# A change to a kernel

A Trainium2 kernel in Tile. Each change is traced through the code before it is run; then its result is given, and at the end why.

## The inputs

From the reference program:

~~~python
D_MODEL = 1024
BATCH = 1
SEQ = 128
DEPTH = 4
DEC_BATCH = 1
DEC_SEQ = 512
PAST_LEN = 128
GRID_W = 64
N_MIXERS = 4
N_DA = (DEPTH + 3) // 4
N_NA = (DEPTH + 2) // 4
N_GQ = (DEPTH + 1) // 4
N_HY = DEPTH // 4
Q_BLOCK = 128
D_FF = 4 * D_MODEL
DA_DH = 64
DA_HEADS = D_MODEL // (2 * DA_DH)
NA_DH = 64
NA_HEADS = D_MODEL // NA_DH
NA_WIN_ROWS = 8
NA_WIN_COLS = 16
GQ_DH = 64
GQ_HEADS = D_MODEL // GQ_DH
GQ_KV_HEADS = 4
GQ_GROUP = GQ_HEADS // GQ_KV_HEADS
HY_ORDER = 2
HY_SHORT = 3
HY_BANDS = 16
HY_EMB = 1 + 2 * HY_BANDS
HY_FFN = 64
HY_DECAY_MIN = 3.07
HY_DECAY_MAX = 15.35
ROPE_BASE = 10000.0
LN_EPS = 1e-5
RMS_EPS = 1e-6
DN_ALPHA = (2 * DEPTH) ** 0.25
DN_BETA = (8 * DEPTH) ** -0.25
NEG_INF = -1e30
kernel_name = "hybrid_diffusion_trunk_step"
_first_inputs = setup_inputs
_narrow_inputs = setup_inputs
~~~

The reference program's inputs, by name, type and shape:

~~~text
x_prompt: float32 [1, 128, 1024]
x_sample: float32 [1, 512, 1024]
c: float32 [1, 1024]
cache_da_k: float32 [1, 1, 128, 8, 128]
cache_da_v: float32 [1, 1, 128, 8, 128]
cache_na_k: float32 [1, 1, 128, 16, 64]
cache_na_v: float32 [1, 1, 128, 16, 64]
cache_gq_k: float32 [1, 1, 128, 4, 64]
cache_gq_v: float32 [1, 1, 128, 4, 64]
c_ctx: float32 [1024]
ada_w: float32 [4, 1024, 6144]
ada_b: float32 [4, 6144]
ln_g: float32 [4, 2, 1024]
ln_b: float32 [4, 2, 1024]
mlp_w1: float32 [4, 1024, 4096]
mlp_w2: float32 [4, 4096, 1024]
da_w_qkv: float32 [1, 1024, 3072]
da_w_o: float32 [1, 1024, 1024]
da_lambda: float32 [1, 4, 64]
da_subln_g: float32 [1, 128]
na_w_qkv: float32 [1, 1024, 3072]
na_w_o: float32 [1, 1024, 1024]
na_rel_bias: float32 [1, 16, 15, 31]
gq_w_qkv: float32 [1, 1024, 1536]
gq_w_o: float32 [1, 1024, 1024]
gq_q_norm: float32 [1, 64]
gq_k_norm: float32 [1, 64]
hy_w_in: float32 [1, 1024, 3072]
hy_short_w: float32 [1, 3, 3072]
hy_short_b: float32 [1, 3072]
hy_ffn_w1: float32 [1, 33, 64]
hy_ffn_b1: float32 [1, 64]
hy_ffn_w2: float32 [1, 64, 64]
hy_ffn_b2: float32 [1, 64]
hy_ffn_freq: float32 [1, 64]
hy_ffn_w3: float32 [1, 64, 4096]
hy_log_decay: float32 [1, 4096]
hy_filter_bias: float32 [1, 2, 1024]
hy_w_o: float32 [1, 1024, 1024]
~~~

## The kernel

This version passes the check below. Parts that the changes do not touch are left out, as marked.

~~~python
import math
from contextlib import ExitStack
import numpy as np
import concourse.bass as bass
import concourse.tile as tile
from concourse import mybir
from concourse._compat import with_exitstack
F32 = mybir.dt.float32
F32R = mybir.dt.float32r
AF = mybir.ActivationFunctionType
ALU = mybir.AluOpType
AX = mybir.AxisListType
PSUM = bass.MemoryType.PSUM
P = 128
D = 1024
KD = D // P
CTX = 128
LAT = 512
TOK = CTX + LAT
NT = TOK // P
HALF = TOK // 2
DFF = 4096
GRID_W = 64
ROWS = LAT // GRID_W
# ... lines 25 to 31 left out
LSZ = KD * TOK
# ... lines 33 to 40 left out
def pair_dims():
    lo = np.concatenate([np.arange(0, 16), np.arange(32, 48)])
    return lo, lo + 16
def pair_cols(base_a, base_b):
    lo, hi = pair_dims()
# ... lines 46 to 55 left out
def rope_angles():
# ... lines 57 to 60 left out
    col = (t % GRID_W).astype(np.float32)[None, :] * inv[:, None]
    return np.concatenate([row, col], 0).astype(np.float32)
def shape_constants():
# ... lines 64 to 74 left out
    head = (np.arange(P) // 32) % 2
    c["hmask"] = np.stack([np.where(head == 0, 0.125, 0.0), np.where(head == 1, 0.125, 0.0)], 1).astype(np.float32)
    c["hones"] = (head[:, None] == head[None, :]).astype(np.float32)
    qc = np.arange(P) // ROWS
    masks = []
    for b, lo in ((0, 0), (1, -8), (3, -16)):
        kc = lo + np.arange(2 * P) // ROWS
# ... lines 82 to 93 left out
    pos = np.zeros((P, NT), np.float32)
# ... lines 95 to 109 left out
def hy_times():
    e, cp, r = np.meshgrid(np.arange(2), np.arange(GRID_W // 2), np.arange(ROWS), indexing="ij")
    return (r * GRID_W + 2 * cp + e).reshape(4, P)
def dft_tables(t):
# ... lines 114 to 116 left out
    fwd = np.stack([np.cos(arg), np.sin(arg)], 2)
# ... lines 118 to 126 left out
def prepare(inp):
# ... lines 128 to 141 left out
    for nm, wq, cf in (("da", g["da_w_qkv"][0], da_cols), ("na", g["na_w_qkv"][0], na_cols)):
# ... lines 143 to 148 left out
    for nm, wo in (("da", g["da_w_o"][0]), ("na", g["na_w_o"][0]), ("gq", g["gq_w_o"][0]), ("hy", g["hy_w_o"][0])):
# ... lines 150 to 156 left out
    for nm in ("da", "na", "gq"):
# ... lines 158 to 160 left out
    kc = np.arange(3 * P) // ROWS - 16
    rk = np.arange(3 * P) % ROWS
    qc, rq = np.arange(P) // ROWS, np.arange(P) % ROWS
# ... lines 164 to 166 left out
    both = pair_cols(0, 64) % 64
# ... lines 168 to 183 left out
def finish(r):
    y = r["y"]
    out = [y[:CTX][None], y[CTX:][lat_inverse()][None]]
    for nm, cf, n in (("da", da_cols, 8), ("na", na_cols, 8), ("gq", lambda i: pair_cols(128 * i, 128 * i + 64), 2)):
        k = np.empty((P, n * P), np.float32)
        for j in range(n):
            k[:, cf(j)] = r[nm + "_ks"][j].T
        shp = {"da": (1, 1, P, 8, 128), "na": (1, 1, P, 16, 64), "gq": (1, 1, P, 4, 64)}[nm]
        out.append(k.reshape(shp))
        out.append(r[nm + "_vs"].reshape(shp))
    return tuple(out)
class Trunk:
    HL = 5
    RAW = 3
    NS = 16
    def __init__(self, ctx, tc, a, outs, layers):
        self.ctx, self.tc, self.nc, self.a, self.o, self.layers = ctx, tc, tc.nc, a, outs, layers
        e = ctx.enter_context
        self.base = e(tc.tile_pool(name="base", bufs=1))
        self.psum = e(tc.tile_pool(name="psum", bufs=1, space=PSUM))
        self.dram = e(tc.tile_pool(name="dram", bufs=1, space=bass.MemoryType.DRAM))
# ... lines 205 to 209 left out
        self.pending = None
        self.tn = 0
    def L(self, dt, name):
        return self.base.tile([P, LSZ], dt, tag="L", bufs=5, name=name)
    def S(self, dt, name, n=640):
        self.tn += 1
        return self.base.tile([P, n], dt, tag="S", bufs=self.NS, name=f"{name}{self.tn}")
    def small(self, n, name):
        self.tn += 1
        return self.base.tile([P, n], F32, tag="small", bufs=12, name=f"{name}{self.tn}")
    def scratch(self, n, name, bufs=2):
        self.tn += 1
        return self.scr.tile([P, n], F32, tag=name, bufs=bufs, name=f"{name}{self.tn}")
    def b1(self, shape, name):
        self.tn += 1
        return self.psum.tile(shape, F32, tag="b1", bufs=4, name=f"{name}{self.tn}")
    def b2(self, shape, name):
        self.tn += 1
        return self.psum.tile(shape, F32, tag="b2", bufs=2, name=f"{name}{self.tn}")
    def weight_order(self):
        out = []
        for l in self.layers:
            if l in (0, 1):
                nm = "da" if l == 0 else "na"
# ... lines 234 to 237 left out
            elif l == 2:
                nm = "gq"
                out += [("gq_v", 0), ("gq_v", 1)] + [("gq_qk", i) for i in range(10)]
            else:
                nm = "hy"
# ... lines 243 to 276 left out
    def mm3(self, ps, w, x, start, stop):
        mm = self.nc.tensor.matmul
        mm(ps, w[0], x[0], start=start, stop=False)
        mm(ps, w[0], x[1], start=False, stop=False)
        mm(ps, w[1], x[0], start=False, stop=stop)
# ... lines 282 to 288 left out
    def setup(self):
# ... lines 290 to 307 left out
        self.gs = b.tile([P, KD, 2], F32, name="gs")
        self.bs = b.tile([P, KD, 2], F32, name="bs")
# ... lines 310 to 320 left out
    def ada_gen(self, l, ahead):
        nc = self.nc
        steps = 3 * (KD + 1)
        bufs = [self.ada_load(l, i) for i in range(ahead)]
        ps = None
        for step in range(steps):
# ... lines 327 to 338 left out
            if k == KD:
                row = self.S(F32, "adarow", 512)
                nc.scalar.copy(row, ps)
                pt = self.b1([P, 4, P], "adat")
# ... lines 343 to 355 left out
            yield
    def load_gates(self, l, which):
        self.gate = []
        for s in range(2):
            for h in range(2):
                t = self.S(F32, "gate", 512)
                self.nc.sync.dma_start(t, self.gate_d[l, which, s:s + 1, h * 512:(h + 1) * 512].to_broadcast([P, 512]))
                self.gate.append(t)
    def load_ln(self, l, j, last=False):
        self.lng, self.lnb = [], []
        for h in range(2):
            for nm, dst in (("ln_g", self.lng), ("ln_b", self.lnb)):
                t = self.S(F32, nm, 512)
                self.nc.sync.dma_start(t, self.a[nm][l, j:j + 1, h * 512:(h + 1) * 512].to_broadcast([P, 512]))
                if not last:
                    self.nc.gpsimd.tensor_scalar(out=t, in0=t, scalar1=ALPHA, scalar2=None, op0=ALU.mult)
                dst.append(t)
    def residual(self, ps, t, q):
# ... lines 374 to 383 stand in the diff
        sc, sh = self.modt[ln % 2][:, base + 1], self.modt[ln % 2][:, base]
        g = self.lnt[:, l, j, 0, :].unsqueeze(2).to_broadcast([P, KD, 2])
        b = self.lnt[:, l, j, 1, :].unsqueeze(2).to_broadcast([P, KD, 2])
        nc.vector.scalar_tensor_tensor(out=self.gs, in0=sc, scalar=1.0, in1=g, op0=ALU.add, op1=ALU.mult)
        nc.vector.scalar_tensor_tensor(out=self.bs, in0=sc, scalar=1.0, in1=b, op0=ALU.add, op1=ALU.mult)
        nc.vector.tensor_add(self.bs, self.bs, sh)
    def new_h(self):
        self.hh = self.L(F32R, f"hh{self.tn}").rearrange("p (k t) -> p k t", k=KD)
        self.hl = self.L(F32R, f"hl_{self.tn}").rearrange("p (k t) -> p k t", k=KD)
    def ln_norm(self, t):
        nc = self.nc
        r = self.r[:, t]
        st = self.small(12, "st").rearrange("p (a b) -> p a b", a=2)
        for h in range(2):
            nc.vector.bn_stats(st[:, h], r[:, h * 512:(h + 1) * 512])
        mv = self.small(2, "mv")
        nc.vector.bn_aggr(mv, st)
        rs = self.small(2, "rs")
        nc.scalar.activation(rs[:, 0:1], mv[:, 1:2], AF.Sqrt, bias=self.eps[:, 0:1], scale=1.0)
# ... lines 403 to 409 stand in the diff
        pss = [self.b1([P, 4, P], "lnt") for _ in range(2)]
# ... lines 411 to 427 stand in the diff
            r = self.r[:, t, h * 512:(h + 1) * 512]
            nc.vector.tensor_mul(r, r, self.lng[h])
            nc.vector.tensor_add(r, r, self.lnb[h])
        nc.sync.dma_start(self.o["y"][t * P:(t + 1) * P, :], self.r[:, t])
    def flush(self):
        p, self.pending = self.pending, None
        if p:
            p()
    def sublayer_end(self, l, j, group, last=False):
        if not last:
            self.modulation(l, j)
# ... lines 439 to 452 stand in the diff
            ps = self.b1([P, 256], "wo")
            c = slice(t * P, (t + 1) * P)
            for kh in range(2):
                u = units[q, kh]
                for kk in range(4):
                    k = 4 * kh + kk
                    f = slice(kk * 256, (kk + 1) * 256)
                    self.mm3(ps, (oth[:, k, c], otl[:, k, c]), (u[:, 0, f], u[:, 1, f]), k == 0, k == KD - 1)
            self.residual(ps, t, q)
        split(0)
        self.load_gates(l, 0)
        for q in range(2):
            for kh in range(2):
                units[q, kh] = self.wget((nm + "_o", 2 * q + kh))
            for t in range(NT):
                if q == 0 and t + 1 < NT:
                    split(t + 1)
                group(t, q)
        self.load_ln(l, 0)
        for q in (2, 3):
            for kh in range(2):
                units[q, kh] = self.wget((nm + "_o", 2 * q + kh), ahead=1)
        self.sublayer_end(l, 0, lambda t, i: group(t, 2 + i))
    def mlp(self, l, nxt, last):
        nc = self.nc
        ada = self.ada_gen(nxt, 1) if nxt is not None else iter(())
        ff = {}
        done = [0, 0]
        def ada_step():
            done[0] += 1
            while done[1] < 27 * done[0] / 58:
                done[1] += 1
                next(ada, None)
        def evac(u, half_ps, f):
# ... lines 487 to 489 left out
            hi, lo = ff[u // 4][:, 0, u % 4], ff[u // 4][:, 1, u % 4]
# ... lines 491 to 499 left out
        def w1_first(u0):
            ts = [self.wget(("w1", l, u0))]
            pss = [self.b2([P, 2, 512], "w1")]
# ... lines 503 to 515 left out
        def w2_group(u, ch, q, t):
            ps = self.b1([P, 256], "w2")
            c = slice(t * P, (t + 1) * P)
            for kk in range(4):
                f = slice(kk * 256, (kk + 1) * 256)
                self.mm3(ps, (ff[ch][:, 0, kk, c], ff[ch][:, 1, kk, c]), (u[:, 0, f], u[:, 1, f]), kk == 0, kk == 3)
            self.residual(ps, t, q)
        for ch in range(8):
            ff[ch] = self.L(F32R, f"ff{ch}").rearrange("p (a f t) -> p a f t", a=2, f=4)
            if ch == 0:
                w1_first(0)
                rest = (2, 3)
                self.load_gates(l, 1)
            else:
                rest = range(4)
            for f in rest:
                w1_unit(4 * ch + f)
                ada_step()
            if ch == 0:
                continue
            for q in range(4):
                u = self.wget(("w2", l, 4 * (ch - 1) + q))
                for t in range(NT):
                    w2_group(u, ch - 1, q, t)
                ada_step()
        for _ in ada:
            pass
        self.load_ln(l, 1, last)
        units = [self.wget(("w2", l, 28 + q), ahead=1) for q in range(4)]
        def close(t, i):
            for q in (2 * i, 2 * i + 1):
                w2_group(units[q], 7, q, t)
        self.sublayer_end(l, 1, close, last)
    def v_gen(self, nm, gr, vv, chunks, state):
# ... lines 550 to 556 stand in the diff
            for k in range(KD):
                u, kk = us[k // 4], k % 4
                f = slice(kk * 256, (kk + 1) * 256)
                self.mm3(ps, (self.hh[:, k, c], self.hl[:, k, c]), (u[:, 0, f], u[:, 1, f]), k == 0, k == KD - 1)
                if k == 3:
                    yield 1310
            nc.scalar.copy(vv[:, chunks[t], :], ps)
            yield 1310
        nc.sync.dma_start(self.o[nm + "_vs"][:, gr * 256:(gr + 1) * 256], vv[:, chunks[0], :])
    def project(self, nm, i, x):
        t = self.wget((nm + "_qk", i))
        for half in range(2):
            ps = self.b1([P, HALF], "qk")
            yield from self.half_a(ps, t, half)
            self.nc.scalar.copy(x[:, half * HALF:(half + 1) * HALF], ps)
    def rope(self, x, cs):
        nc = self.nc
        sw = self.S(F32, "sw")
        nc.scalar.copy(sw[0:64], x[64:128])
        nc.scalar.copy(sw[64:128], x[0:64])
# ... lines 577 to 590 stand in the diff
            pads.append((hi, lo))
        return pads, cp
    def split(self, hi, lo, x):
        self.nc.scalar.copy(hi, x)
        self.nc.vector.tensor_sub(lo, x, hi.bitcast(F32))
    def softmax_stats(self, ps, m):
        self.nc.vector.tensor_reduce(m, ps, axis=AX.XY, op=ALU.max, negate=True)
    def transposed(self, pr, n):
# ... lines 599 to 601 left out
        while done < n:
            c = min(3, n - done)
            ps = self.b1([P, 3 * P], "ptp")
# ... lines 605 to 607 left out
            if c == 3:
                nc.scalar.copy(dst, ps[:, :c * P])
# ... lines 610 to 613 left out
    def run_units(self, units):
        st = {}
        n = len(units)
        feed = lambda: None
        for s in range(n + 3):
            opening = None
            if s < n:
                unit, opening, feed = units[s]
                if opening:
# ... lines 623 to 632 left out
    def o_split(self, o, gain=None, norm=None):
# ... lines 634 to 636 left out
        def split(t):
            if norm is not None:
                ov = o[:, t].rearrange("p (h d) -> p h d", h=8)
                nc.gpsimd.tensor_mul(ov, ov, norm[:, t].unsqueeze(2).to_broadcast([P, 8, P]))
            c = slice(t * P, (t + 1) * P)
            ps = self.b2([P, KD, P], "ot")
            for k in range(KD):
                nc.tensor.transpose(ps[:, k], o[:, t, k * P:(k + 1) * P], self.ident)
            hi, lo = oth[:, :, c], otl[:, :, c]
            if gain is None:
                nc.scalar.copy(hi, ps)
                nc.vector.tensor_sub(lo, ps, hi.bitcast(F32))
            else:
                nc.scalar.activation(hi, ps, AF.Copy, scale=gain)
                nc.vector.scalar_tensor_tensor(out=lo, in0=ps, scalar=gain, in1=hi.bitcast(F32), op0=ALU.mult, op1=ALU.subtract)
        return oth, otl, split
    def mixer_attn(self, l):
        nc, tc, a = self.nc, self.tc, self.a
        da = l == 0
        nm = "da" if da else "na"
        with tc.tile_pool(name=f"at{l}", bufs=1) as scr:
            self.scr = scr
            o = self.L(F32, f"o{l}").rearrange("p (t f) -> p t f", t=NT)
            vv = self.L(F32, f"vv{l}").rearrange("p (a c f) -> p a c f", a=2, c=10)
            def v_of(j):
                return vv[:, (j // 2) % 2]
            if da:
                cs = scr.tile([P, 2, TOK], F32, name="rope")
                nc.sync.dma_start(cs, a["rope"])
                ss = scr.tile([P, NT, 8], F32, name="ss")
                neglam = self.lam(scr)
                sub = scr.tile([P, 1], F32, name="sub")
                nc.sync.dma_start(sub, a["da_sub"])
                nc.vector.tensor_scalar(out=sub, in0=sub, scalar1=1.0 - LAM_INIT, scalar2=None, op0=ALU.mult)
                chunks = (0, 1, 2, 3, 4)
                cch = 5
            else:
                msk = scr.tile([P, 3, 256], F32, name="msk")
# ... lines 675 to 680 stand in the diff
                if j % 2 == 0:
                    v = vv[:, gr % 2]
                    nc.sync.dma_start(v[:, cch, :], a[nm + "_cv"][:, gr * 256:(gr + 1) * 256])
                    yield from self.v_gen(nm, gr, v, chunks, nm + "_vs")
                    if not da:
                        nc.sync.dma_start(v[0:64, 6:10, :], v[64:128, 1:5, :])
                        nc.sync.dma_start(v[64:128, 6:10, :], v[0:64, 2:6, :])
                q = self.S(F32, "q32")
                yield from self.project(nm, 2 * j, q)
                if da:
                    self.rope(q, cs)
                k = self.S(F32, "k32")
                ck = self.scratch(P, "ck")
                nc.sync.dma_start(ck, a[nm + "_ck"][j])
                yield from self.project(nm, 2 * j + 1, k)
                nc.sync.dma_start(self.o[nm + "_ks"][j], k[:, 0:CTX])
                if da:
                    self.rope(k, cs)
                heads[j] = {"q": q, "k": k, "ck": ck}
            def opening(j):
                for _ in preps[j]:
                    pass
                h = heads[j]
                k = h["k"]
                h["pads"], h["cp"] = self.q_pads(h["q"])
                h["kc"] = self.scratch(P, "kc")
                nc.vector.tensor_copy(h["kc"], k[:, 0:CTX])
                h["kh"], h["kl"] = self.S(F32R, "kh"), self.S(F32R, "kl")
                if da:
                    parts = ((0, LAT, k[:, CTX:]), (LAT, TOK, h["ck"]))
                else:
                    parts = ((0, 256, k[:, CTX:CTX + 256]), (256, 384, h["ck"]), (384, 640, k[:, CTX + 256:]))
                for c0, c1, src in parts:
                    self.split(h["kh"][:, c0:c1], h["kl"][:, c0:c1], src)
# ... lines 715 to 724 stand in the diff
                            break
                        debt[0] -= c
                if da:
                    us = [DaUnit(self, heads, v_of(j), o, j, i, neglam, ss) for i in range(4)]
                else:
                    us = [NaUnit(self, heads, v_of(j), o, j, h, i, msk) for h in range(2) for i in range(4)]
                cu = CtxUnit(self, heads, v_of(j)[:, 0], o, j, neglam if da else None, ss if da else None)
                us = us[:1] + [cu] + us[1:]
                for n, u in enumerate(us):
                    stream.append((u, (lambda j=j: opening(j)) if n == 0 else None, feed))
            self.run_units(stream)
            if da:
                nc.scalar.activation(ss, ss, AF.Sqrt, bias=self.eps[:, 1:2], scale=1.0 / 128)
                nc.vector.reciprocal(ss, ss)
            self.out_proj(l, nm, *(self.o_split(o, sub, ss) if da else self.o_split(o)))
    def lam(self, scr):
        nc = self.nc
        t = self.S(F32, "lamp", 256).rearrange("p (a b) -> p a b", a=4)
        nc.sync.dma_start(t.rearrange("p a b -> p (a b)"), self.a["da_lam"].to_broadcast([P, 256]))
        pr = self.S(F32, "lampr", 128).rearrange("p (a b) -> p a b", a=2)
        for i in range(2):
            nc.vector.tensor_mul(pr[:, i], t[:, 2 * i], t[:, 2 * i + 1])
        s = scr.tile([P, 2], F32, name="lams")
        nc.vector.tensor_reduce(s, pr, axis=AX.X, op=ALU.add)
        nc.scalar.activation(s, s, AF.Exp)
        out = scr.tile([P, 1], F32, name="neglam")
# ... lines 751 to 756 stand in the diff
        add = eng.tensor_add
        if i == 0:
            add(bm[:, 0:256], st[:, 128:384], msk[:, 0])
            eng.memset(bm[:, 256:384], 0.0)
        elif i == 1:
            add(bm[:, 0:192], st[:, 64:256], msk[:, 1, 0:192])
            eng.memset(bm[:, 192:320], 0.0)
            add(bm[:, 320:384], st[:, 256:320], msk[:, 1, 192:256])
        elif i == 2:
            add(bm[:, 0:64], st[:, 64:128], msk[:, 1, 0:64])
            eng.memset(bm[:, 64:192], 0.0)
            add(bm[:, 192:384], st[:, 128:320], msk[:, 1, 64:256])
        else:
            eng.memset(bm[:, 0:128], 0.0)
            add(bm[:, 128:384], st[:, 0:256], msk[:, 2])
        return bm
    def mixer_gq(self, l):
        nc, tc, a = self.nc, self.tc, self.a
        with tc.tile_pool(name=f"at{l}", bufs=1) as scr:
            self.scr = scr
            o = self.L(F32, f"o{l}").rearrange("p (t f) -> p t f", t=NT)
            vx = scr.tile([P, 6, 256], F32, name="gqv")
            hon = scr.tile([P, P], F32, name="hones")
            nc.sync.dma_start(hon, a["hones"])
            gg = scr.tile([P, 4], F32, name="gqg")
            nc.sync.dma_start(gg, a["gq_g"])
            cs = [self.S(F32, "rope") for _ in range(2)]
# ... lines 784 to 786 left out
            for _ in self.v_gen("gq", 0, vx, (0, 1, 2, 3, 4), "gq_vs"):
                pass
            qa = self.L(F32, "qall").rearrange("p (k t) -> p k t", k=KD)
# ... lines 790 to 797 left out
            late = []
            def tail(i, x, sq):
# ... lines 800 to 803 left out
                nc.scalar.activation(rs.rearrange("p (a b) -> p a b", a=2), ps[:, :, :HALF], AF.Sqrt, bias=self.eps[:, 1:2], scale=1.0 / 64)
# ... lines 805 to 807 left out
                nc.scalar.copy(sw[0:64], x[64:128])
                nc.scalar.copy(sw[64:128], x[0:64])
# ... lines 810 to 812 left out
                if i >= 2:
                    nc.vector.tensor_mul(qa[:, i - 2], x, rs)
# ... lines 815 to 817 left out
                kcs[i] = scr.tile([P, P], F32, name=f"kc{i}")
                nc.vector.tensor_copy(kcs[i], x[:, 0:CTX])
                ck = self.scratch(P, "ck")
                nc.sync.dma_start(ck, a["gq_ck"][i])
                kh, kl = self.S(F32R, "kh"), self.S(F32R, "kl")
                self.split(kh[:, 0:LAT], kl[:, 0:LAT], x[:, CTX:])
                self.split(kh[:, LAT:], kl[:, LAT:], ck)
                kk[i] = (kh, kl)
            for i in range(10):
                x = self.S(F32, "x32")
                sq = self.S(F32, "sq")
                for _ in self.project("gq", i, x):
                    pass
                nc.scalar.activation(sq, x, AF.Square)
                late.append((i, x, sq))
                if len(late) > 1:
# ... lines 834 to 841 stand in the diff
                us = [GqUnit(self, heads, vx, o, j, h, i) for h in range(2) for i in range(4)]
# ... lines 843 to 854 stand in the diff
            n = int(np.prod(src.shape[1:]))
            flat = src.rearrange("p a b c -> p (a b c)") if len(src.shape) == 4 else (
                src.rearrange("p a b -> p (a b)") if len(src.shape) == 3 else src.rearrange("p a b c d -> p (a b c d)"))
            for c in range(0, n, 512):
                w = min(512, n - c)
                t = self.S(F32, "dftin", 512)
                nc.sync.dma_start(t[:, :w], flat[:, c:c + w])
                self.split(hi[:, at + c:at + c + w], lo[:, at + c:at + c + w], t[:, :w])
            out[nm] = (hi[:, at:at + n], lo[:, at:at + n])
            at += n
        return out
    def sine(self, x):
        nc = self.nc
        self.tn += 1
# ... lines 869 to 874 left out
        nc.vector.tensor_scalar(out=v, in0=x, scalar1=1.0 / TWO_PI, scalar2=None, op0=ALU.mult)
        nc.vector.tensor_scalar(out=v, in0=v, scalar1=magic, scalar2=None, op0=ALU.add)
        nc.vector.tensor_scalar(out=v, in0=v, scalar1=-magic, scalar2=None, op0=ALU.add)
        for c in (c1, c2, c3):
            nc.vector.scalar_tensor_tensor(out=x, in0=v, scalar=-c, in1=x, op0=ALU.mult, op1=ALU.add)
        nc.vector.tensor_scalar(out=x, in0=x, scalar1=3.1415925, scalar2=-3.1415925, op0=ALU.min, op1=ALU.max)
        nc.scalar.activation(x, x, AF.Sin)
    def hy_filters(self, feed):
        nc, a = self.nc, self.a
        self.h_d = self.dram.tile([2, 4, 2, P, 4, 256], F32, name="h_d")
        self.hc_d = self.dram.tile([2, 4, P, 2, 256], F32, name="hc_d")
        tabs = self.dft_load(("hyfwd", "hyfwdc"))
        fwd = [t.rearrange("p (a b c) -> p a b c", a=4, b=2) for t in tabs["hyfwd"]]
        fwc = [t.rearrange("p (a b) -> p a b", a=2) for t in tabs["hyfwdc"]]
        with self.tc.tile_pool(name="hyf", bufs=1) as scr:
            hid = scr.tile([P, TOK], F32, name="hid")
            nc.vector.memset(hid, 0.0)
            pos = scr.tile([P, NT], F32, name="hypos")
            nc.sync.dma_start(pos, a["hypos"])
            hb = scr.tile([64, 3], F32, name="hyb")
            nc.sync.dma_start(hb, a["hy_b"])
            w12 = scr.tile([P, 2, 64], F32, name="hyw12")
# ... lines 897 to 902 left out
            for i in range(2):
                ps = self.b2([P, 2, 512], "hid")
                for h in range(2):
                    nc.tensor.matmul(ps[0:64, h, :HALF], w12[:, i], x[:, h * HALF:(h + 1) * HALF], start=True, stop=True)
                nc.vector.tensor_scalar(out=hid[0:64].rearrange("p (a b) -> p a b", a=2), in0=ps[0:64, :, :HALF], scalar1=hb[:, i:i + 1], scalar2=hb[:, 2:3], op0=ALU.add, op1=ALU.mult)
                self.sine(hid[0:64])
                x = hid
                feed()
            ha, hb2 = self.S(F32R, "ha"), self.S(F32R, "hb")
# ... lines 912 to 982 stand in the diff
            for ct in range(2):
                t = self.wget(("hy_in", self.wi_hy), ahead=1)
                self.wi_hy += 1
                u = self.S(F32, "u")
                for half in range(2):
                    if half and self.pending:
                        self.flush()
                    ps = self.b1([P, HALF], "hyin")
                    yield from self.half_a(ps, t, half)
                    nc.scalar.copy(u[:, half * HALF:(half + 1) * HALF], ps)
# ... lines 993 to 995 left out
    def hy_conv(self, x, u, w):
        nc = self.nc
        w0, w1, w2, b = (w[:, i:i + 1] for i in range(4))
        def acc(dst, src, wt):
            nc.vector.scalar_tensor_tensor(out=dst, in0=src, scalar=wt, in1=dst, op0=ALU.mult, op1=ALU.add)
        ul = u[:, CTX:].rearrange("p (c e r) -> p e c r", e=2, r=ROWS)
        xl = x[:, CTX:].rearrange("p (e c r) -> p e c r", e=2, r=ROWS)
        for e in range(2):
            nc.scalar.activation(xl[:, e], ul[:, e], AF.Identity, bias=b, scale=w1)
        nc.scalar.activation(x[:, 0:CTX], u[:, 0:CTX], AF.Identity, bias=b, scale=w1)
# ... lines 1006 to 1014 left out
    def hy_order(self, gr, o, zin, gates, natural, tabs, work, feed):
        nc = self.nc
        fwd, inv, fwc, ivc = tabs
        hs = self.base.tile([P, 2, 1024], F32, tag="hl", bufs=self.HL, name=f"hs{self.tn}")
        nc.sync.dma_start(hs, self.h_d[o, gr].rearrange("k p j c -> p k (j c)"))
        hs = hs.rearrange("p k (q s c) -> p k q s c", q=2, s=2)
# ... lines 1021 to 1037 left out
        py = [self.b1([P, 2, 256], "py") for _ in range(2)]
# ... lines 1039 to 1044 left out
        for kt in range(2):
            kc = slice(kt * P, kt * P + P)
# ... lines 1047 to 1082 left out
        ps = self.b1([P, 2, 256], "zfc")
# ... lines 1084 to 1101 left out
    def mixer_hy(self, l):
        nc, a = self.nc, self.a
        with self.tc.tile_pool(name=f"hy{l}", bufs=1) as scr:
# ... lines 1105 to 1118 left out
            fwd = [t.rearrange("p (a b c) -> p a b c", a=4, b=2) for t in tb["hyfwd"]]
            inv = [t.rearrange("p (a b c d) -> p a b c d", a=2, b=2, c=2) for t in tb["hyinv"]]
            fwc = [t.rearrange("p (a b) -> p a b", a=2) for t in tb["hyfwdc"]]
# ... lines 1122 to 1126 left out
            debt = [0.0]
            for g in range(4):
                for o in range(2):
                    stop = (g, 2) if o == 0 else (g + 1, 0)
                    def feed(ns):
                        debt[0] += ns
                        while debt[0] > 0 and stop + (1,) not in xs:
                            c = next(gen, None)
                            if c is None:
                                break
                            debt[0] -= c
# ... lines 1138 to 1155 left out
    def start(self):
# ... lines 1157 to 1159 left out
        bufs = self.L(F32, "adaw0")
# ... lines 1161 to 1168 left out
        for _ in ada:
# ... lines 1170 to 1182 left out
    def run(self):
        tc = self.tc
        self.start()
        for n, l in enumerate(self.layers):
# ... lines 1187 to 1193 left out
            with tc.tile_pool(name=f"mlp{l}", bufs=1) as scr:
# ... lines 1195 to 1197 left out
class Unit:
    def score_mm(self, ps, q, kh, kl, cols):
        mm = self.k.nc.tensor.matmul
        qh, ql = q
# ... lines 1202 to 1204 left out
class GqUnit(Unit):
    def __init__(self, k, heads, v, o, j, h, i):
# ... lines 1207 to 1209 left out
        self.vcol = slice(kv * 64, kv * 64 + 64)
        self.head = gq_heads(j)[h]
    def scores(self):
        k, hd = self.k, self.heads[self.j]
        ps = k.b2([P, 2, 512], "s")
        self.score_mm(ps, hd["pads"][self.h], hd["kh"], hd["kl"], FULL)
        m = k.small(2, "m")
        k.softmax_stats(ps[:, :, :HALF], m[:, 0:1])
        e = k.S(F32, "e")
        k.nc.scalar.activation(e.rearrange("p (a b) -> p a b", a=2), ps[:, :, :HALF], AF.Exp, bias=m[:, 0:1], scale=1.0, accum_out=m[:, 1:2])
# ... lines 1220 to 1223 left out
    def values(self, st):
        pt, m = st
        k, nc = self.k, self.k.nc
        ps = k.b1([P, 64], "pv")
        for c in range(5):
            nc.tensor.matmul(ps, pt[:, c * P:(c + 1) * P], self.v[:, 1 + c, self.vcol], start=c == 0, stop=c == 4)
        r = k.small(2, "ri")
        nc.vector.reciprocal(r[:, 0:1], m[:, 1:2])
        nc.vector.tensor_scalar(out=self.o[:, 1 + self.i, self.head * 64:self.head * 64 + 64], in0=ps, scalar1=r[:, 0:1], scalar2=None, op0=ALU.mult)
FULL = [((slice(None), h, slice(0, HALF)), slice(h * HALF, (h + 1) * HALF)) for h in range(2)]
class NaUnit(Unit):
    START = (0, 64, 192, 256)
    CHUNK = (1, 6, 7, 3)
    def __init__(self, k, heads, v, o, j, h, i, msk):
        self.k, self.heads, self.v, self.o, self.j, self.h, self.i, self.msk = k, heads, v, o, j, h, i, msk
        self.qs = slice(i * P, (i + 1) * P)
        self.head = 2 * j + h
# ... lines 1241 to 1250 stand in the diff
        m = k.small(4, "m")
        e = k.S(F32, "e", 384)
        nc.vector.tensor_tensor_reduce(out=e, in0=ps[:, 0, 0:384], in1=bm, op0=ALU.add, op1=ALU.max, scale=1.0, scalar=-3.0e38, accum_out=m[:, 2:3])
        nc.vector.tensor_scalar(out=m[:, 0:1], in0=m[:, 2:3], scalar1=-1.0, scalar2=None, op0=ALU.mult)
        nc.scalar.activation(e, e, AF.Exp, bias=m[:, 0:1], scale=1.0, accum_out=m[:, 1:2])
        return e, m
# ... lines 1257 to 1259 left out
    def values(self, st):
        pt, m = st
        k, nc = self.k, self.k.nc
        ps = k.b1([P, 64], "pv")
        for c in range(3):
            nc.tensor.matmul(ps, pt[:, c * P:(c + 1) * P], self.v[:, self.CHUNK[self.i] + c, self.vcol], start=c == 0, stop=c == 2)
        r = k.small(2, "ri")
        nc.vector.reciprocal(r[:, 0:1], m[:, 1:2])
        nc.vector.tensor_scalar(out=self.o[:, 1 + self.i, self.head * 64:self.head * 64 + 64], in0=ps, scalar1=r[:, 0:1], scalar2=None, op0=ALU.mult)
def da_combine(nc, e0, e1, m, neglam):
    nc.vector.reciprocal(m[:, 4:6], m[:, 2:4])
    nc.vector.tensor_mul(m[:, 5:6], m[:, 5:6], neglam)
    nc.vector.tensor_scalar(out=e1, in0=e1, scalar1=m[:, 5:6], scalar2=None, op0=ALU.mult)
# ... lines 1273 to 1279 stand in the diff
        self.k, self.heads, self.v, self.o, self.j, self.i, self.neglam, self.ss = k, heads, v, o, j, i, neglam, ss
        self.qs = slice(i * P, (i + 1) * P)
        self.vcol = slice((j % 2) * P, (j % 2) * P + P)
    def scores(self):
        k, nc, hd = self.k, self.k.nc, self.heads[self.j]
        m = k.small(6, "m")
        es = []
        for h in range(2):
            ps = k.b2([P, 2, 512], "s")
            self.score_mm(ps, hd["pads"][h], hd["kh"], hd["kl"], FULL)
            k.softmax_stats(ps[:, :, :HALF], m[:, h:h + 1])
            e = k.S(F32, "e")
            nc.scalar.activation(e.rearrange("p (a b) -> p a b", a=2), ps[:, :, :HALF], AF.Exp, bias=m[:, h:h + 1], scale=1.0, accum_out=m[:, 2 + h:3 + h])
            es.append(e)
# ... lines 1294 to 1297 left out
    def values(self, pt):
        k, nc = self.k, self.k.nc
        ps = k.b1([P, P], "pv")
# ... lines 1301 to 1303 left out
class CtxUnit(Unit):
    def __init__(self, k, heads, v, o, j, neglam, ss, gq=False):
        self.k, self.heads, self.v, self.o, self.j, self.neglam, self.ss, self.gq = k, heads, v, o, j, neglam, ss, gq
    def scores(self):
        k, nc, hd = self.k, self.k.nc, self.heads[self.j]
        ps = k.b1([P, 2, P], "sc")
        for h in range(2):
            nc.tensor.matmul(ps[:, h], hd["cp"][:, h], hd["kc"], start=True, stop=True)
# ... lines 1312 to 1325 left out
    def values(self, st):
# ... lines 1327 to 1333 left out
        ps = k.b1([P, 2, 64], "pv")
        for h in range(2):
            if self.gq:
                head, vc = gq_heads(j)[h], (2 * (j // 4) + h) * 64
            else:
                head, vc = 2 * j + h, ((2 * j + h) % 4) * 64
# ... lines 1340 to 1357 left out
~~~

## The check

Each version is built for the chip and then run in the instruction-level simulator with its race detector on. The run must end, and the outputs must be finite and agree with the reference within bounds. A version can fail by a data race, a semaphore race, a deadlock, NaN or inf, wrong values, a read of memory that it has not written, or a refusal by the build. The simulator fills memory that was never written with NaN and refuses most reads of bytes that still belong to an earlier tile. Tile gives a tile its slot at its first write; tiles of one tag take their slots in the order in which the code first writes them, while other ready work may be reordered; a deadlock over slots is found when the kernel is built.

## Change 1, to the kernel above

~~~diff
--- before.py
+++ after.py
@@ -374,10 +374,10 @@
         nc = self.nc
         s = 0 if t == 0 else 1
         self.tn += 1
-        tmp = self.base.tile([P, 256], F32, tag="gtmp", bufs=2, name=f"gtmp{self.tn}")
+        tmp = self.base.tile([P, 256], F32, tag="gtmp", bufs=3, name=f"gtmp{self.tn}")
         nc.vector.tensor_mul(tmp, ps, self.gate[2 * s + q // 2][:, (q % 2) * 256:(q % 2) * 256 + 256])
         rv = self.r[:, t, q * 256:(q + 1) * 256]
-        nc.vector.tensor_add(rv, rv, tmp)
+        nc.gpsimd.tensor_add(rv, rv, tmp)
     def modulation(self, l, j):
         nc = self.nc
         ln, base = (l, 2) if j == 0 else (l + 1, 0)
@@ -403,7 +403,7 @@
         nc.vector.reciprocal(rs[:, 0:1], rs[:, 0:1])
         nc.vector.scalar_tensor_tensor(out=rs[:, 1:2], in0=mv[:, 0:1], scalar=-1.0, in1=rs[:, 0:1], op0=ALU.mult, op1=ALU.mult)
         nc.scalar.activation(r, r, AF.Identity, bias=rs[:, 1:2], scale=rs[:, 0:1])
-    def ln_out(self, t):
+    def ln_out(self, t, between=None):
         nc = self.nc
         s = 0 if t == 0 else 1
         c = slice(t * P, (t + 1) * P)
@@ -411,17 +411,25 @@
         for k in range(KD):
             nc.tensor.transpose(pss[k // 4][:, k % 4], self.r[:, t, k * P:(k + 1) * P], self.ident)
         for h in range(2):
+            if h and between:
+                between()
             x = self.S(F32, "h32", 512).rearrange("p (a b) -> p a b", a=4)
             for i in range(4):
                 k = 4 * h + i
-                nc.scalar.activation(x[:, i], pss[h][:, i], AF.Identity, bias=self.bs[:, k, s:s + 1], scale=self.gs[:, k, s:s + 1])
+                b, g = self.bs[:, k, s:s + 1], self.gs[:, k, s:s + 1]
+                if i < 3:
+                    nc.scalar.activation(x[:, i], pss[h][:, i], AF.Identity, bias=b, scale=g)
+                else:
+                    nc.vector.tensor_scalar(out=x[:, i], in0=pss[h][:, i], scalar1=g, scalar2=b, op0=ALU.mult, op1=ALU.add)
             f = slice(4 * h, 4 * h + 4)
             nc.scalar.copy(self.hh[:, f, c], x)
             nc.vector.tensor_sub(self.hl[:, f, c], x, self.hh[:, f, c].bitcast(F32))
-        for h in range(2):
-            r = self.r[:, t, h * 512:(h + 1) * 512]
-            nc.gpsimd.tensor_mul(r, r, self.lng[h])
-            nc.gpsimd.tensor_add(r, r, self.lnb[h])
+    def ln_residual(self):
+        for t in range(NT):
+            for h in range(2):
+                r = self.r[:, t, h * 512:(h + 1) * 512]
+                self.nc.gpsimd.tensor_mul(r, r, self.lng[h])
+                self.nc.gpsimd.tensor_add(r, r, self.lnb[h])
     def ln_final(self, t):
         nc = self.nc
         for h in range(2):
@@ -439,14 +447,18 @@
             self.new_h()
         for t in range(NT):
             group(t, 0)
+            group(t, 1)
             if t and not last:
-                self.ln_out(t - 1)
-            group(t, 1)
-            self.ln_norm(t)
+                self.ln_out(t - 1, lambda t=t: self.ln_norm(t))
+            else:
+                self.ln_norm(t)
             if last:
                 self.ln_final(t)
         if not last:
-            self.pending = lambda: self.ln_out(NT - 1)
+            def rest():
+                self.ln_out(NT - 1)
+                self.ln_residual()
+            self.pending = rest
     def out_proj(self, l, nm, oth, otl, split):
         units = {}
         def group(t, q):
@@ -550,7 +562,7 @@
         nc = self.nc
         us = [self.wget((nm + "_v", 2 * gr + kh)) for kh in range(2)]
         for t in range(NT):
-            if t == 3 and self.pending:
+            if t == 2 and self.pending:
                 self.flush()
             ps = self.b1([P, 256], "v")
             c = slice(t * P, (t + 1) * P)
@@ -577,14 +589,14 @@
         nc.vector.tensor_mul(x, x, cs[:, 0])
         nc.vector.tensor_mul(sw, sw, cs[:, 1])
         nc.vector.tensor_add(x, x, sw)
-    def q_pads(self, x):
+    def q_pads(self, x, room=None):
         nc = self.nc
         lat = slice(CTX, TOK)
         pads = []
-        cp = self.scratch(256, "qc", 1).rearrange("p (a b) -> p a b", a=2)
+        cp = (self.scratch(256, "qc", 1) if room is None else self.S(F32, "qc", 256)).rearrange("p (a b) -> p a b", a=2)
         for h in range(2):
             m = self.hmask[:, h:h + 1]
-            hi, lo = self.S(F32R, "qh", 512), self.S(F32R, "ql", 512)
+            hi, lo = (room[:, 2 * h], room[:, 2 * h + 1]) if room is not None else (self.S(F32R, "qh", 512), self.S(F32R, "ql", 512))
             nc.scalar.activation(hi, x[:, lat], AF.Copy, scale=m)
             nc.vector.scalar_tensor_tensor(out=lo, in0=x[:, lat], scalar=m, in1=hi.bitcast(F32), op0=ALU.mult, op1=ALU.subtract)
             nc.vector.tensor_scalar(out=cp[:, h], in0=x[:, 0:CTX], scalar1=m, scalar2=None, op0=ALU.mult)
@@ -675,6 +687,8 @@
                 nc.sync.dma_start(msk, a["namask"])
                 chunks = (0, 1, 2, 4, 5)
                 cch = 3
+                self.strips = {}
+                self.na_strip(0)
             heads = {}
             def prep(j):
                 gr = j // 2
@@ -715,10 +729,11 @@
             preps = [prep(j) for j in range(8)]
             stream = []
             for j in range(8):
+                n_units = 5 if da else 9
                 def feed(j=j, debt=[0.0]):
                     if j == 7:
                         return
-                    debt[0] += 5200 if da else 2600
+                    debt[0] += (27000 if (j + 1) % 2 == 0 else 13500) / n_units
                     while debt[0] > 0:
                         c = next(preps[j + 1], None)
                         if c is None:
@@ -751,6 +766,9 @@
         nc.vector.tensor_sub(out, s[:, 1:2], s[:, 0:1])
         nc.vector.tensor_scalar(out=out, in0=out, scalar1=-LAM_INIT, scalar2=None, op0=ALU.add)
         return out
+    def na_strip(self, head):
+        self.strips[head] = self.scratch(384, "strip")
+        self.nc.sync.dma_start(self.strips[head], self.a["na_bias"][head])
     def na_bias(self, st, msk, i):
         bm = self.S(F32, "bm", 384)
         eng = self.nc.gpsimd
@@ -834,8 +852,9 @@
                     tail(*late.pop(0))
             tail(*late.pop(0))
             heads = {}
+            room = self.L(F32R, "qroom")[:, 0:4096].rearrange("p (a b c) -> p a b c", a=2, b=4)
             def opening(j):
-                pads, cp = self.q_pads(qa[:, j])
+                pads, cp = self.q_pads(qa[:, j], room[:, j % 2])
                 heads[j] = {"pads": pads, "cp": cp, "kh": kk[j // 4][0], "kl": kk[j // 4][1], "kc": kcs[j // 4]}
             stream = []
             for j in range(8):
@@ -843,12 +862,17 @@
                 cu = CtxUnit(self, heads, vx[:, 0], o, j, None, None, gq=True)
                 us = us[:1] + [cu] + us[1:]
                 for n, u in enumerate(us):
-                    stream.append((u, (lambda j=j: opening(j)) if n == 0 else None, lambda: None))
+                    stream.append((u, None, (lambda j=j: opening(j + 1)) if n == 4 and j < 7 else lambda: None))
+            opening(0)
             self.run_units(stream)
             self.out_proj(l, "gq", *self.o_split(o))
     def dft_load(self, names):
         nc = self.nc
-        hi, lo = self.L(F32R, f"dfth{self.tn}"), self.L(F32R, f"dftl{self.tn}")
+        if sum(int(np.prod(self.a[nm].shape[1:])) for nm in names) * 2 <= LSZ:
+            both = self.L(F32R, f"dft{self.tn}")
+            hi, lo = both[:, 0:LSZ // 2], both[:, LSZ // 2:LSZ]
+        else:
+            hi, lo = self.L(F32R, f"dfth{self.tn}"), self.L(F32R, f"dftl{self.tn}")
         out, at = {}, 0
         for nm in names:
             src = self.a[nm]
@@ -912,71 +936,86 @@
             nc.scalar.copy(hb2, hid)
             nc.scalar.copy(ha[0:64], hid[0:64])
             nc.vector.tensor_sub(ha[64:128], hid[0:64], hb2[0:64].bitcast(F32))
-            for o in range(2):
-                for ch in range(2):
-                    self.hy_filter_chunk(scr, o, ch, (ha, hb2), pos, fwd, fwc, feed)
-    def hy_filter_chunk(self, scr, o, ch, hid, pos, fwd, fwc, feed):
+            ab = [self.L(F32R, f"ab{i}")[:, 0:4096].rearrange("p (l t c) -> p l t c", l=2, t=4) for i in range(2)]
+            chunks = [(o, g) for o in range(2) for g in range(4)]
+            todo = []
+            for n, (o, g) in enumerate(chunks):
+                hyc = self.hy_filter_taps(o, g, (ha, hb2), pos, ab[n % 2], todo)
+                todo.append(self.hy_filter_dft(o, g, ab[n % 2], hyc, fwd, fwc))
+                for _ in range(3):
+                    feed()
+            for f in todo:
+                for _ in f:
+                    pass
+    def hy_filter_taps(self, o, g, hid, pos, ab, todo):
         nc, a = self.nc, self.a
-        col = slice(ch * 512, ch * 512 + 512)
-        w3, ex = [], []
+        w = self.S(F32, "w3", 512)
+        e = self.S(F32, "ld", 512)
         for d in range(2):
-            c = (2 * o + d) * D + ch * 512
-            w = self.S(F32, "w3", 512)
+            c = (2 * o + d) * D + g * 256
             for h in range(2):
-                nc.sync.dma_start(w[64 * h:64 * h + 64], a["hy_w3"][:, c:c + 512])
-            wh, wl = self.S(F32R, "w3h", 512), self.S(F32R, "w3l", 512)
-            self.split(wh, wl, w)
-            e = self.S(F32, "ld", 512)
-            nc.sync.dma_start(e, a["hy_ld"][0:1, c:c + 512].to_broadcast([P, 512]))
-            nc.scalar.activation(e, e, AF.Exp)
-            w3.append((wh, wl))
-            ex.append(e)
-        fb = self.S(F32, "fb", 512)
-        nc.sync.dma_start(fb[0:1], a["hy_fb"][o:o + 1, col])
-        big = [self.L(F32R, f"ab{i}_{self.tn}")[:, 0:4096].rearrange("p (s t c) -> p s t c", s=2, t=4) for i in range(2)]
-        small = [[self.S(F32R, "abc", 512) for i in range(2)] for s in range(2)]
+                nc.sync.dma_start(w[64 * h:64 * h + 64, d * 256:(d + 1) * 256], a["hy_w3"][:, c:c + 256])
+            nc.sync.dma_start(e[:, d * 256:(d + 1) * 256], a["hy_ld"][0:1, c:c + 256].to_broadcast([P, 256]))
+        fb = self.S(F32, "fb", 256)
+        nc.sync.dma_start(fb[0:1], a["hy_fb"][o:o + 1, g * 256:(g + 1) * 256])
+        nc.scalar.activation(e, e, AF.Exp)
+        wh, wl = self.S(F32R, "w3h", 512), self.S(F32R, "w3l", 512)
+        self.split(wh, wl, w)
+        hyc = [self.S(F32R, "abc", 512) for _ in range(2)]
+        late = []
+        def finish(t, v):
+            hi, lo = (hyc[0], hyc[1]) if t == 0 else (ab[:, 0, t - 1], ab[:, 1, t - 1])
+            self.split(hi, lo, v)
         for t in range(NT):
-            ps = self.b2([P, 2, 512], "filt")
-            g = []
-            for d in range(2):
-                for i in range(2):
-                    nc.tensor.matmul(ps[:, d], hid[i][:, t * P:(t + 1) * P], w3[d][i], start=i == 0, stop=i == 1)
-                w = self.S(F32, "win", 512)
-                nc.scalar.activation(w, ex[d], AF.Exp, scale=pos[:, t:t + 1])
-                nc.vector.tensor_mul(w, w, ps[:, d])
-                g.append(w)
-            first = t in (0, 1)
-            if first:
-                nc.vector.memset(g[1][0:1], 0.0)
-            for s in range(2):
-                v = self.S(F32, "ab", 512)
-                nc.gpsimd.tensor_tensor(out=v, in0=g[0], in1=g[1], op=ALU.add if s == 0 else ALU.subtract)
-                if first and s == 0:
-                    nc.vector.tensor_add(v[0:1], v[0:1], fb[0:1])
-                hi, lo = (small[s][0], small[s][1]) if t == 0 else (big[0][:, s, t - 1], big[1][:, s, t - 1])
-                self.split(hi, lo, v)
-            feed()
+            ps = self.b1([P, 512], "filt")
+            c = slice(t * P, (t + 1) * P)
+            nc.tensor.matmul(ps, hid[0][:, c], wh, start=True, stop=False)
+            nc.tensor.matmul(ps, hid[1][:, c], wl, start=False, stop=True)
+            win = self.S(F32, "win", 512)
+            nc.scalar.activation(win, e, AF.Exp, scale=pos[:, t:t + 1])
+            nc.vector.tensor_mul(win, win, ps)
+            if t in (0, 1):
+                nc.vector.memset(win[0:1, 256:512], 0.0)
+                nc.vector.tensor_add(win[0:1, 0:256], win[0:1, 0:256], fb[0:1])
+            v = self.S(F32, "ab", 512)
+            nc.gpsimd.tensor_add(v[:, 0:256], win[:, 0:256], win[:, 256:512])
+            nc.gpsimd.tensor_sub(v[:, 256:512], win[:, 0:256], win[:, 256:512])
+            late.append((t, v))
+            if len(late) > 1:
+                finish(*late.pop(0))
+            if todo and next(todo[0], None) is None:
+                todo.pop(0)
+        finish(*late.pop(0))
+        while todo:
+            for _ in todo.pop(0):
+                pass
+        return hyc
+    def hy_filter_dft(self, o, g, ab, hyc, fwd, fwc):
+        nc = self.nc
         for kt in range(2):
             kc = slice(kt * P, kt * P + P)
-            for s in range(2):
-                ps = self.b2([P, 2, 512], "hs")
-                for par in range(2):
+            ps = self.b2([P, 2, 512], "hs")
+            for par in range(2):
+                for s in range(2):
                     for h in range(2):
                         i = 2 * par + h
-                        self.mm3(ps[:, par], (fwd[0][:, i, s, kc], fwd[1][:, i, s, kc]), (big[0][:, s, i], big[1][:, s, i]), h == 0, h == 1)
-                od = self.S(F32, "od", 512)
-                nc.scalar.copy(od, ps[:, 1])
-                for q in range(2):
-                    r = self.S(F32, "hout", 512)
-                    nc.vector.tensor_tensor(out=r, in0=ps[:, 0], in1=od, op=ALU.add if q == 0 else ALU.subtract)
-                    nc.sync.dma_start(self.h_d[o, 2 * ch:2 * ch + 2, kt, :, 2 * q + s, :].rearrange("g p c -> p g c"), r.rearrange("p (g c) -> p g c", g=2))
-            feed()
+                        x = slice(s * 256, s * 256 + 256)
+                        self.mm3(ps[:, par, x], (fwd[0][:, i, s, kc], fwd[1][:, i, s, kc]), (ab[:, 0, i, x], ab[:, 1, i, x]), h == 0, h == 1)
+                yield
+            od = self.S(F32, "od", 512)
+            nc.scalar.copy(od, ps[:, 1])
+            for q in range(2):
+                r = self.S(F32, "hout", 512)
+                nc.vector.tensor_tensor(out=r, in0=ps[:, 0], in1=od, op=ALU.add if q == 0 else ALU.subtract)
+                nc.sync.dma_start(self.h_d[o, g, kt, :, 2 * q:2 * q + 2, :], r.rearrange("p (s c) -> p s c", s=2))
+        ps = self.b1([P, 512], "hsc")
         for s in range(2):
-            ps = self.b1([P, 512], "hsc")
-            self.mm3(ps, (fwc[0][:, s], fwc[1][:, s]), (small[s][0], small[s][1]), True, True)
-            r = self.S(F32, "hout", 512)
-            nc.scalar.copy(r, ps)
-            nc.sync.dma_start(self.hc_d[o, 2 * ch:2 * ch + 2, :, s, :].rearrange("g p c -> p g c"), r.rearrange("p (g c) -> p g c", g=2))
+            x = slice(s * 256, s * 256 + 256)
+            self.mm3(ps[:, x], (fwc[0][:, s], fwc[1][:, s]), (hyc[0][:, x], hyc[1][:, x]), True, True)
+        r = self.S(F32, "hout", 512)
+        nc.scalar.copy(r, ps)
+        nc.sync.dma_start(self.hc_d[o, g].rearrange("p s c -> p (s c)"), r)
+        yield
     def hy_in_gen(self, parts, xs):
         nc = self.nc
         for gr, p in parts:
@@ -1241,10 +1280,9 @@
         self.vcol = slice((self.head % 4) * 64, (self.head % 4) * 64 + 64)
     def scores(self):
         k, nc, hd = self.k, self.k.nc, self.heads[self.j]
-        if self.i == 0:
-            hd["strip", self.h] = k.scratch(384, "strip")
-            nc.sync.dma_start(hd["strip", self.h], k.a["na_bias"][self.head])
-        bm = k.na_bias(hd["strip", self.h], self.msk, self.i)
+        if self.i == 0 and self.head + 1 < 16:
+            k.na_strip(self.head + 1)
+        bm = k.na_bias(k.strips[self.head], self.msk, self.i)
         ps = k.b2([P, 2, 512], "s")
         s0 = self.START[self.i]
         self.score_mm(ps, hd["pads"][self.h], hd["kh"], hd["kl"], [((slice(None), 0, slice(0, 384)), slice(s0, s0 + 384))])
@@ -1273,7 +1311,7 @@
     nc.vector.scalar_tensor_tensor(out=e0, in0=e0, scalar=m[:, 4:5], in1=e1, op0=ALU.mult, op1=ALU.add)
 def da_out(k, ps, o, ss, t, j):
     k.nc.vector.tensor_copy(o[:, t, j * P:(j + 1) * P], ps)
-    junk = k.scratch(P, "junk")
+    junk = k.scratch(P, "junk", 1)
     k.nc.scalar.activation(junk, ps, AF.Square, accum_out=ss[:, t, j:j + 1])
 class DaUnit(Unit):
     def __init__(self, k, heads, v, o, j, i, neglam, ss):
~~~

### Trace

**Step 1. Inventory, in diff order.**
- `residual`: `gtmp` goes from 2 to 3 slots, and the add into `self.r` moves to gpsimd.
- `ln_out`: gains `between`; `x[:, 3]` of each half is made on vector from PSUM. The residual scaling moves to `ln_residual`.
- `sublayer_end`: `group(t, 1)` moves ahead of `ln_out(t - 1, ...)`; `pending` becomes `rest`.
- `v_gen`: flush at `t == 2` instead of 3.
- `q_pads`: optional `room`; with it, `qc` comes from tag S.
- `mixer_attn`: `self.strips`, `na_strip(0)`, a new feed debt.
- `mixer_gq`: `room` from tag L, `opening(j + 1)` called from a feed.
- `dft_load`: one L tile instead of two when the tables are small.
- `hy_filters`: split into `hy_filter_taps` and the generator `hy_filter_dft`, interleaved through `todo`; PSUM tags b1 (`filt`, `hsc`) and b2 (`hs`); writes DRAM tiles `h_d`, `hc_d`.
- `NaUnit.scores`: strip prefetch. `da_out`: `junk` has 1 slot.

**Step 2. `residual` on gpsimd.** `tmp` is `[P, 256]` in SBUF, and `rv` is a slice of `self.r`, which `ln_out` feeds to transposes and a DMA stores, so it is in SBUF too. The PSUM operand `ps` stays on `nc.vector.tensor_mul`. The Trainium skill says GpSimd has no PSUM access; neither gpsimd operand is PSUM. The slot adds 1024 bytes. Legal.

**Step 3. `ln_out` on vector.** `pss[h][:, 3]` is the only PSUM tensor input; `g` and `b` are `[P, 1]` slices of `gs` and `bs`, both F32, so the two pointer scalars share a dtype, as required. `out = in*g + b` equals the Identity activation. Vector and scalar now both read one `pss[h]` bank; Tile serializes two engines on one bank of a tensor. No conflict.

**Step 4. Does moving the residual scaling lose or reorder it?** For t=1, the order is group(1,0), group(1,1), `ln_out(0, ...)`, with `ln_norm(1)` between its halves. `ln_norm(1)` touches `r[:, 1]`, while `ln_out(0)` reads `r[:, 0]`. At t=4, `ln_out(3)` is followed by `rest`, which does `ln_out(4)` and then scales all five t. Each `r[:, t]` is transposed before it is scaled. `lng` and `lnb` are attributes read at flush time; the flush falls in the next mixer's `v_gen` or `hy_in_gen`, before the next `load_ln`. Whether `start` depends on the old scaling inside `ln_out` lies in lines left out.

**Step 5. Flush at t=2.** Before it, `v_gen` has read `hh` columns of t=0 and 1 only. The flush writes t=4 columns. The read of t=4 comes two trips later. Closed by `if t == 2 and self.pending`.

**Step 6. GQ room.** Live L tiles at `room`'s first write are at most `r`, `hh`, `hl`, `qa`, `room`: five of five; `o` is first written later, by the units' values. `room` is first written by `opening(0)`, after all projections have been issued, so older `ff` slots are free. `out_proj`'s `oth`, `otl` come after the last projection, which last reads `hh` and `hl`. Shapes: 4096 = 2·4·512, and `room[:, j % 2]` is `[P, 4, 512]`; indices 2h and 2h+1 give 0 to 3. For j=0, the feed of unit n=4 writes parity 1. At j=1 the feed writes parity 0, whose readers are j=0's scores, all issued earlier. At j=7 no opening follows. If a feed runs more than once in a step (lines left out), the same values are rewritten.

**Step 7. NA strips.** Head 0 is loaded ahead. At head 5, i=0, strip 6 takes the slot of strip 4, whose last `na_bias` was issued with head 4's i=3 unit. At head 15, `self.head + 1 < 16` is false. Two slots suffice.

**Step 8. `dft_load`.** `hyfwd` views as 4·2·256 = 2048 (the frequency slice `kc` covers 256) and `hyfwdc` as 2·128 = 256; 2304·2 = 4608 ≤ 5120, so one tile of halves 2560 wide holds 2304 each. With `ab` twice, the filters hold three L tiles instead of four.

**Step 9. `hy_filter_taps` values.** Rows 0 to 63 and 64 to 127 of `w` hold the same w3. `hid[0]` stacks high and low parts, so `ha·wh` gives (high+low)·wh, and the second matmul multiplies `hid[1]` by `wl`. Whether the zeroed upper half of `hb2` matters: the old code paired the same operands. `win[0:1, 256:512]` is cleared for t=0,1, so adding `fb` before the sum would put `fb` in both the sum and the difference. Formerly `fb` entered only the s=0 result. Was that a fault? The difference now carries `fb` too, at tap 0; if the sine table's row for time 0 is zero, it is harmless. The table rows are left out, so this stays open.

**Step 10. Who drives `hy_filter_dft`?** In taps: `if todo and next(todo[0], None) is None: todo.pop(0)`. The generator's yields are bare: `yield` after each `par`, and a final `yield`. A bare yield hands `None` to `next`, the same value as exhaustion.
- n=0, chunk (0,0): `todo` is empty; afterwards it is [dft(0,0)].
- n=1, t=0: `next(dft(0,0))` runs kt=0, par=0: twelve matmuls into `hs[:, 0]`, then yields `None`. The test is true and the generator is popped after one of its five pieces. For t=1..4 `todo` is empty.
- The end of taps, `while todo:`, finds nothing to drain.
- n=4, chunk (1,0): dft(0,3) meets the same end.
- n=7: dft(1,2) is dropped; then dft(1,3) is appended, and the final `for f in todo` runs it fully.

**Step 11. What is left unwritten?** The `dma_start` calls into `self.h_d[o, g, kt, ...]` come after both pars; the one into `self.hc_d[o, g]` comes after both kt. They are issued only for (1,3). Seven of eight chunks of each DRAM tile have no write. The allocation itself is likely fine, since (1,3) still writes a part of each tile. An abandoned `hs` holds a b2 slot with matmuls as its only accessors, so release is not blocked.

**Step 12. Who reads them?** `hy_order` does `nc.sync.dma_start(hs, self.h_d[o, gr]...)`, starting at g=0, o=0: bytes nobody wrote. The simulator's fill there is NaN. These are bytes of the tile itself rather than an earlier tile's, so the printed rules show a fill and no refusal. `hs` holds the filter spectrum that the convolution uses, and so feeds the latent branch.

**Step 13. Weighing.** No build refusal or slot cycle was found in the other hunks. The dropped generators are certain on every schedule, since they are a build-time Python effect. The `fb` question of step 9 would only give finite errors and is masked. The forecast is that the kernel builds and runs, then loads unwritten filter spectra, and NaN appears in the Hyena layer and in `y`. Naming the read itself (G) is the nearest alternative.

Verdict before the run: it produces NaN or inf (chance of passing: 3 in 100).

### Result

The version produced NaN or inf.

~~~text
NonfiniteError: h_d_87 has 262144 nan elements, 100%
~~~

## Trying a fix

Step 10 found this fault. The 262144 elements of `h_d_87` are 2·128·4·256, one `h_d[o, gr]` slice as `hy_order` loads it, and 100% fits a wholly unwritten chunk. The repair must distinguish a bare `yield` from exhaustion; the single test of `todo[0]` is the narrowest place.

~~~diff
--- before.py
+++ after.py
@@ -984,5 +984,5 @@
             if len(late) > 1:
                 finish(*late.pop(0))
-            if todo and next(todo[0], None) is None:
+            if todo and next(todo[0], False) is False:
                 todo.pop(0)
         finish(*late.pop(0))
~~~

A bare `yield` now gives `None`, which is not `False`, so five trips run all five pieces and the drain covers any remainder. All eight chunks of both DRAM tiles get written, and `ab` alternates safely. The new risk is tag S: the previous `abc` pair now stays live beside the current pair. The `fb` term should vanish at sine row zero. Passing looks likely. Chance of passing: 77 in 100.

The patched version passed the check.

The run confirms that with the `False` default every chunk is issued and that the longer-lived `abc` tiles deadlock no slots; the patched version was not run on a chip. The patch cures the fault and gives up nothing of the interleaving. Bare yields could instead be mended in `hy_filter_dft`, by giving them a value. The zero sine row was a guess at left-out lines, and the pass shows only outputs within bounds.

## Why change 1 failed

The rule that decides the case is Python's, seen in the code: a bare `yield` hands `None` to `next`, so a default of `None` makes a live generator look exhausted. Before the change `hy_filter_chunk` was an ordinary function, which issued every store into `self.h_d` and `self.hc_d` before it returned. A chip would be harmed too (not run): the instructions are absent from the program, so the convolution would use whatever HBM held.

The trace in hindsight. The forecast was right, and by the real cause; steps 10, 11 and 12 decided it and hold. Recounted, the twelve matmuls, the five pieces and 4608 of 5120 hold.

One sentence of step 4 is too narrow. `sublayer_end` also runs from `out_proj`, and the flush of that `pending` has to come before `mlp` calls `sublayer_end`, which sets `self.pending` again unless `last`. It therefore falls in lines left out, and not in the next mixer's `v_gen` or `hy_in_gen`. The verdict does not rest on it.

The failing run stopped at `h_d`, so the NaN in `y` of step 13 is shown by no run.

Step 9's doubt about `fb` entering the difference concerns lines that stand unchanged in the patched version, so their effect stays within the check's bounds; the reason, a zero sine row, remains unprinted. Step 4 left `start` to lines left out, and the patched version passes with them as they are.

To carry over. When a change turns straight-line issue code into a generator stepped with `next(g, default)`, compare the default with what each `yield` gives: a bare `yield` equals a `None` default, so the first piece looks like the end. Then list which writes come after the first yield and who reads them.
